# A change to a kernel

A Trainium2 kernel in Tile for eight cores. Each change is traced through the code before it is run; then its result is given, and at the end why.

## The inputs

From the reference program:

~~~python
D_MODEL = 1024
BATCH = 1
SEQ = 256
DEPTH = 2
CTX_LEN = 256
GRID_W = 64
D_FF = 2816
GLA_HEADS = 4
GLA_DK = 128
GLA_DV = 256
GLA_KEY = GLA_HEADS * GLA_DK
GLA_VAL = GLA_HEADS * GLA_DV
GLA_GATE_RANK = 16
GLA_GATE_TEMP = 16.0
GLA_CHUNK = 64
CONV_WIDTH = 1024
MLA_HEADS = 8
MLA_Q_RANK = 512
MLA_KV_RANK = 256
MLA_NOPE = 128
MLA_ROPE = 64
MLA_V = 128
ATTN_BLOCK = 128
ROPE_THETA = 10000.0
N_BRANCH = 3
N_MOD = 9
LN_EPS = 1e-6
DEEPNORM_ALPHA = (2.0 * DEPTH) ** 0.25
DEEPNORM_BETA = (8.0 * DEPTH) ** -0.25
IN_SIZES = (GLA_KEY, GLA_KEY, GLA_VAL, GLA_VAL, GLA_GATE_RANK, GLA_GATE_RANK,
            CONV_WIDTH, CONV_WIDTH, CONV_WIDTH,
            MLA_Q_RANK, MLA_KV_RANK, MLA_ROPE,
            N_BRANCH * D_MODEL)
IN_WIDTH = GLA_KEY * 2 + GLA_VAL * 2 + GLA_GATE_RANK * 2 + CONV_WIDTH * 3 + MLA_Q_RANK + MLA_KV_RANK + MLA_ROPE + N_BRANCH * D_MODEL
kernel_name = "hybrid_gla_shortconv_mla_dit_trunk"
_drawn_inputs = setup_float32
def setup_float32(seed: int = 0) -> dict:
    key = jax.random.key(0)
    ks = jax.random.split(key, 32)
    nrm = lambda k, shape, s: jax.random.normal(k, shape, jnp.float32) * s
    d = D_MODEL
    return {
        "x": nrm(ks[0], (BATCH, SEQ, d), 1.0),
        "c": nrm(ks[1], (BATCH, d), 1.0),
        "ctx": nrm(ks[2], (BATCH, CTX_LEN, d), 1.0),
        "c_ctx": nrm(ks[3], (d,), 1.0),
        "ada_w": nrm(ks[4], (DEPTH, d, N_MOD * d), d ** -0.5),
        "ada_b": nrm(ks[5], (DEPTH, N_MOD * d), 0.01),
        "ln_w": 1.0 + nrm(ks[6], (DEPTH, 3, d), 0.01),
        "ln_b": nrm(ks[7], (DEPTH, 3, d), 0.01),
        "ffn_w13": nrm(ks[8], (DEPTH, 2, d, 2 * D_FF), d ** -0.5),
        "ffn_w2": nrm(ks[9], (DEPTH, 2, D_FF, d), D_FF ** -0.5 * DEEPNORM_BETA),
        "w_in": nrm(ks[10], (DEPTH, d, IN_WIDTH), d ** -0.5),
        "b_gate": nrm(ks[11], (DEPTH, N_BRANCH * d), 0.01),
        "gla_decay_w": nrm(ks[12], (DEPTH, 2, GLA_GATE_RANK, GLA_KEY), GLA_GATE_RANK ** -0.5),
        "gla_decay_b": nrm(ks[13], (DEPTH, 2, GLA_KEY), 0.01),
        "gla_norm": 1.0 + nrm(ks[14], (DEPTH, GLA_VAL), 0.01),
        "gla_proj": nrm(ks[15], (DEPTH, GLA_VAL, d), GLA_VAL ** -0.5),
        "conv_w": nrm(ks[16], (DEPTH, 3, CONV_WIDTH), 3 ** -0.5),
        "conv_proj": nrm(ks[17], (DEPTH, CONV_WIDTH, d), CONV_WIDTH ** -0.5),
        "mla_q_norm": 1.0 + nrm(ks[18], (DEPTH, MLA_Q_RANK), 0.01),
        "mla_w_uq": nrm(ks[19], (DEPTH, MLA_Q_RANK, MLA_HEADS * (MLA_NOPE + MLA_ROPE)), MLA_Q_RANK ** -0.5),
        "mla_kv_norm": 1.0 + nrm(ks[20], (DEPTH, MLA_KV_RANK), 0.01),
        "mla_w_ukv": nrm(ks[21], (DEPTH, MLA_KV_RANK, MLA_HEADS * (MLA_NOPE + MLA_V)), MLA_KV_RANK ** -0.5),
        "mla_proj": nrm(ks[22], (DEPTH, MLA_HEADS * MLA_V, d), (MLA_HEADS * MLA_V) ** -0.5),
        "w_out": nrm(ks[23], (DEPTH, d, d), d ** -0.5 * DEEPNORM_BETA),
    }
def setup_float32(seed=0):
    import zlib
    import numpy as np
    out = dict(_drawn_inputs(seed))
    spreads = {}
    factors = {'ada_b': 4.446,
     'b_gate': 8.0,
     'gla_decay_b': 8.0,
     'gla_norm': 8.0,
     'mla_q_norm': 8.0,
     'mla_w_uq': 2.723,
     'mla_kv_norm': 8.0}
    for name, (base, spread) in spreads.items():
        noise = np.random.default_rng([zlib.crc32(name.encode()), seed]).standard_normal(out[name].shape)
        drawn = base * np.exp(spread * noise) if base else spread * noise
        out[name] = jnp.asarray(drawn.astype(out[name].dtype))
    for name, factor in factors.items():
        out[name] = (out[name] * factor).astype(out[name].dtype)
    return out
def setup_inputs():
    return {k: jnp.asarray(v).astype(jnp.bfloat16) for k, v in setup_float32(0).items()}
~~~

## The kernel

This version passes the check below. Parts that the changes do not touch are left out, as marked.

~~~python
import numpy as np
from concourse import mybir
import concourse.bass as bass
BF = mybir.dt.bfloat16
F32 = mybir.dt.float32
F16 = mybir.dt.float16
U16 = mybir.dt.uint16
I32 = mybir.dt.int32
AF = mybir.ActivationFunctionType
OP = mybir.AluOpType
P = 128
ALL = ("core_a", "core_b", "hbm")
ALPHA = 4.0 ** 0.25
EPS = 1e-6
TOK = 256
OWN = 32
DF = 352
# ... lines 18 to 31 stand in the diff
        "gla_norm": (None, ALL),
        "gla_proj": (None, None, ALL),
        "conv_w": (None, None, ALL),
        "conv_proj": (None, None, ALL),
        "mla_w_uq": (None, None, ALL),
        "mla_w_ukv": (None, None, ALL),
        "mla_proj": (None, None, ALL),
        "w_out": (None, ALL, None),
    }
def _tables():
    i = np.arange(128)
    same = (i[:, None] // 64) == (i[None, :] // 64)
    mf = (same & (i[:, None] <= i[None, :])).astype(np.float32)
    mb = (same & (i[:, None] >= i[None, :])).astype(np.float32)
    t = np.arange(256)
    rows, cols = t // 64, t % 64
    inv = (10000.0 ** (-np.arange(16, dtype=np.float32) / 16)).astype(np.float32)
    tab = np.zeros((128, 256), np.float32)
    for base, pos in ((0, rows), (32, cols)):
# ... lines 51 to 55 left out
    eye = np.eye(128, dtype=np.float32)
    perm = np.concatenate([np.arange(16, 32), np.arange(0, 16), np.arange(48, 64), np.arange(32, 48)])
    rp = np.zeros((128, 128), np.float32)
    rp[:64, :64] = np.eye(64)
    rp[perm, 64 + np.arange(64)] = 1.0
    jj = np.tile(np.eye(64, dtype=np.float32), (2, 2))
    return np.concatenate([eye, mf, mb, tab, rp, jj], axis=1)
def _selectors():
    s = np.zeros((8, 128, 8), np.float32)
    for r in range(8):
        for q in range(8):
            if q // 2 == r // 2:
                s[r, :, q] = 1.0 / 256
    return s
class Kernel:
    def __init__(self, tc, ins, out):
        self.tc, self.nc, self.ins, self.out = tc, tc.nc, ins, out
        self.flip = 0
    def ps(self, dt=F32):
        return self.pp.tile([P, 512 if dt == F32 else 1024], dt, name="ps", tag="ps", bufs=8)
    def wk(self, shape, dt, tag, bufs=2):
        for key, (names, n) in SHARED_TAGS.items():
            if tag in names:
                return self.wp.tile(shape, dt, name=tag, tag=key, bufs=n)
        return self.wp.tile(shape, dt, name=tag, tag=tag, bufs=bufs)
    def mm(self, out, lhsT, rhs, start, stop):
        return self.nc.tensor.matmul(out, lhsT=lhsT, rhs=rhs, start=start, stop=stop, skip_group_check=True)
    def evac(self, out, in_):
        self.flip ^= 1
        if self.flip:
            self.nc.scalar.copy(out, in_)
        else:
            self.nc.vector.tensor_copy(out, in_)
    def send(self, dst, src, pattern, form):
        sem = self.sems.pop(0)
        inc = self.cc.remote_dma_broadcast_einops(dst, src, remote_sem=sem, **{form: pattern})
        self.cc.wait_inc(sem, 16, acquire=[self.sync_ap.get(id(dst), dst)])
    def allgather(self, dst, src):
        self.send(dst, src, "R p f -> S p R f", "repeat")
    def run(self):
        tc, nc, ins = self.tc, self.nc, self.ins
        self.sync_ap = {}
        with tc.sbuf_pool(name="consts", bufs=1) as cp, tc.sbuf_pool(name="weights", bufs=1) as wtp, \
                tc.sbuf_pool(name="work", bufs=2) as wp, tc.psum_pool(name="psum", bufs=8) as pp, tc.tile_pool(name="dram", bufs=1, space=bass.MemoryType.DRAM) as dp:
            self.cp, self.wtp, self.wp, self.pp = cp, wtp, wp, pp
            self.hall = [cp.tile([P, 8, 256], F16, name=f"hall{g}") for g in range(2)]
            self.yr = [cp.tile([P, 8, 256], F16, name=f"yr{g}") for g in range(2)]
# ... lines 103 to 132 stand in the diff
                self.ln_stage(l, 0, g)
            self.load_ffn(l, 1)
# ... lines 135 to 137 left out
            if last:
                self.ln_stage(l, 1, 0)
# ... lines 140 to 194 stand in the diff
        self.glr = []
        for g in range(2):
            t = cp.tile([33, 256], F16, name=f"glr{g}")
            nc.gpsimd.memset(t[32:33, :], 1.0)
            self.glr.append(t)
# ... lines 200 to 203 left out
        for l in range(2):
            t = cp.tile([33, 256], BF, name=f"dw{l}")
            nc.gpsimd.memset(t[:], 0.0)
            for d in range(2):
# ... lines 208 to 235 stand in the diff
            nc.sync.dma_start(out=stg2[b + 6:b + 7, :], in_=ins["gla_norm"][l:l + 1, :])
            nc.sync.dma_start(out=stg2[b + 7:b + 11, :], in_=ins["mla_q_norm"][l].rearrange("(k p) -> k p", p=P))
            nc.sync.dma_start(out=stg2[b + 11:b + 13, :], in_=ins["mla_kv_norm"][l].rearrange("(k p) -> k p", p=P))
        ps = self.ps(BF)
        nc.tensor.transpose(ps[:, 0:26], stg2[:], self.eye[0:26, 0:26])
# ... lines 241 to 312 stand in the diff
        w13 = []
        for h in range(2):
# ... lines 315 to 325 stand in the diff
    def load_mixer(self, l):
        nc, ins, pid = self.nc, self.ins, self.pid
        src = ins["w_in"][l].rearrange("(k p) c -> p k c", p=P)
        hq = (pid // 2) * 128
        segs = {"lat": 6176, "q": hq, "k": hq + 512, "v": pid * 128 + 1024, "r": pid * 128 + 2048,
                "glr": 3072, "z7": pid * 128 + 4128, "z8": pid * 128 + 5152, "z6": pid * 128 + 3104,
                "g0": pid * 128 + 7008, "g1": pid * 128 + 8032, "g2": pid * 128 + 9056}
        w = {}
        def load(s):
# ... lines 335 to 348 stand in the diff
        for s in ("r", "z7", "z8", "z6", "g0", "g1", "g2"):
# ... lines 350 to 415 stand in the diff
        w13, w2 = self.wff[l, i]
        h = self.h[g]
        hid = self.wk([P, 3, 256], F16, "hid")
        for m, rows in enumerate(FF_ROWS):
            ps = self.ps()
            for j in range(2):
                for k in range(8):
# ... lines 423 to 432 stand in the diff
        yr = self.yr[g]
        def bc(v):
            return v.unsqueeze(2).to_broadcast([P, 8, OWN])
        ps = self.ps()
# ... lines 437 to 448 stand in the diff
        mean, ex2 = st[:, 0:32], st[:, 32:64]
# ... lines 450 to 467 stand in the diff
            for k in range(8):
                nc.tensor.transpose(pt[0:OWN, k * 128:(k + 1) * 128], zb[:, k, :], self.eye16[:])
            o = self.wk([OWN, 1024], BF, "outtok", 1)
            nc.vector.tensor_copy(o[:], pt[0:OWN, :])
            self.send(self.fin[:], o[:], "R p f -> S (R p) f", "repeat")
# ... lines 473 to 479 stand in the diff
            nc.vector.tensor_tensor(out=hf[:], in0=hm[:], in1=bc(B1[:, :, g]), op=OP.add)
            nc.scalar.copy(hl[:, 0], hf[:])
            nc.vector.tensor_tensor(out=hl[:, 1], in0=hf[:], in1=hl[:, 0], op=OP.subtract)
        else:
            nc.vector.tensor_tensor(out=hl[:, 0], in0=hm[:], in1=bc(B1[:, :, g]), op=OP.add)
        self.allgather(self.hall[g][:], hl[:, 0].rearrange("p k t -> p (k t)"))
        if s == 0:
            self.latents(l, g, hl)
        hall = self.hall[g]
        self.h[g] = lambda k: hall[:, :, k * OWN:(k + 1) * OWN]
# ... lines 490 to 496 stand in the diff
        nc, w = self.nc, self.wmix[l]
        ps = self.ps()
        for m in range(7):
            mc = 64 if m == 6 else 128
            for k in range(8):
                self.mm(ps[0:mc, m * 64:m * 64 + 64].rearrange("p (s t) -> p s t", s=2), w["lat"][:, k, m * 128:m * 128 + mc], hl[:, :, k, :], k == 0, k == 7)
        lt = self.wk([P, 7, OWN], F32, "l_lt")
        lo = self.wk([P, 7, OWN], F32, "l_t")
        pv = ps[:, 0:448].rearrange("p (m s t) -> p m s t", m=7, s=2)
        nc.scalar.copy(lo[:, 0:6], pv[:, 0:6, 1, :])
# ... lines 507 to 523 stand in the diff
            kc = self.wk([P, OWN], F32, "l_kc")
            nc.vector.tensor_tensor(out=kc[:], in0=rk[:, 0:OWN], in1=self.rown[:], op=OP.mult)
# ... lines 526 to 535 stand in the diff
        self.allgather(self.lat[g][:], ln[:].rearrange("p m s t -> p (m s t)"))
    def project(self, out, w, g):
        h = self.h[g]
        for k in range(8):
            self.mm(out, w[:, k, :], h(k), k == 0, k == 7)
# ... lines 541 to 553 left out
    def gla(self, l, g, full):
# ... lines 555 to 581 left out
        bc = self.ps()
# ... lines 583 to 656 left out
        sq = self.wk([P, 256], BF, "g_sq")
        nc.scalar.activation(sq[:], po[:, 0:256], AF.Square)
        on = self.wk([P, 256], F32, "g_on")
        nc.vector.tensor_scalar(on[:], po[:, 0:256], self.vec2[:, l, 6:7], None, op0=OP.mult)
        ss = self.ps()
        for a in range(2):
            self.mm(ss[:, a:a + 1], sq[:, a * 128:(a + 1) * 128], self.onecol[:], True, True)
        row = self.wk([P, 2], F32, "g_row")
        nc.vector.tensor_copy(row[:], ss[:, 0:2])
        self.allgather(self.stat[l][g][:], row[:])
# ... lines 667 to 676 stand in the diff
            d = self.wk([P, 128], F16, "diag", 4)
            self.nc.vector.tensor_scalar(d[:], self.eye16[:], cols[:, i:i + 1], None, op0=OP.mult)
            self.mm(out[:, i * 128:(i + 1) * 128], self.ones[1][:], d[:], True, True)
    def gla_finish(self, l, g, u):
        nc = self.nc
        pick = self.wk([P, 8, 2], F32, "g_pick")
# ... lines 683 to 691 stand in the diff
        nc.vector.tensor_tensor(out=ub[:], in0=u[:], in1=rs[:, 0:256], op=OP.mult)
        self.allgather(self.br[g][0][:], ub[:])
    def conv(self, l, g):
        nc, w = self.nc, self.wmix[l]
        ps = self.ps()
        self.project(ps[:, 0:256], w["z7"], g)
        self.project(ps[:, 256:512], w["z8"], g)
        z7 = self.wk([P, 256], F32, "c_z7")
# ... lines 700 to 707 left out
        nc.vector.scalar_tensor_tensor(out=t[:], in0=pad[:, 2:258], scalar=self.vec2[:, l, 2:3], in1=t[:], op0=OP.mult, op1=OP.add)
        cb = self.wk([P, 256], F16, "c_cb")
        nc.vector.tensor_tensor(out=cb[:], in0=p6[:, 0:256], in1=t[:], op=OP.mult)
        self.allgather(self.br[g][1][:], cb[:])
    def gates(self, l, g):
        nc, w = self.nc, self.wmix[l]
        sig = self.wk([P, 3, 256], F16, "gateS")
        for j in range(3):
# ... lines 716 to 723 stand in the diff
        self.nc.vector.tensor_tensor(out=lo, in0=src, in1=hi, op=OP.subtract)
    def mla(self, l, g, full):
        nc, w = self.nc, self.wmix[l]
        lat = self.lat[g][:].rearrange("p r (m s t) -> p m s r t", m=7, s=2)
        if g == 1:
            self.kn = self.wk([P, 2, 2, 256], F16, "m_kn", 1)
            self.vv = self.wk([P, 4, 128], F16, "m_vv", 1)
# ... lines 731 to 737 left out
        ps = self.ps()
# ... lines 739 to 768 left out
        for a in range(2):
# ... lines 770 to 779 left out
            nm = self.wk([P, 1], F32, "m_nm")
# ... lines 781 to 795 left out
    def merge(self, l, g, E):
        nc, w = self.nc, self.wmix[l]
        acc = None
        mb = self.wk([P, 256], F16, "mg_mb")
        for n, j in enumerate((1, 0, 2)):
            ps = self.ps()
            for k in range(8):
                self.mm(ps[:, 0:256], w["p%d" % j][:, k, :], self.br[g][j][:, k, :], k == 0, k == 7)
            t = self.wk([P, 256], F32, "mg_t%d" % n)
            nc.vector.tensor_tensor(out=t[:], in0=ps[:, 0:256], in1=E[:, j, :], op=OP.mult)
# ... lines 806 to 811 stand in the diff
~~~

## The check

Each version is built for the chip and then run in the instruction-level simulator with its race detector on. The run must end, and the outputs must be finite and agree with the reference within bounds. A version can fail by a data race, a semaphore race, a deadlock, NaN or inf, wrong values, a read of memory that it has not written, or a refusal by the build. The simulator fills memory that was never written with NaN and refuses most reads of bytes that still belong to an earlier tile. Tile gives a tile its slot at its first write; tiles of one tag take their slots in the order in which the code first writes them, while other ready work may be reordered; a deadlock over slots is found when the kernel is built. The race detector takes semaphore waits and drains, with what follows from them, as order. Queue order serves between TensorE's matmuls and transposes, except in the row-tile case below; on another engine it does not order a compute instruction's write after an earlier compute instruction's read, whatever the distance. It also counts as data races, when nothing orders them, two engines on one PSUM bank and 32-partition quadrant, reads included; two matmuls from different row tiles of one tiling mode into one bank and quadrant; and two Pool instructions in which different Q7 cores both read or both write the same 16 partitions, the cores being counted from each operand's start partition. A wait on an engine's compute instruction covers its earlier compute instructions. Most reads of SBUF or PSUM bytes last written under another tensor's name are refused, padding included.

## Change 1, to the kernel above

~~~diff
--- before.py
+++ after.py
@@ -18,14 +18,13 @@
 CORES = [list(range(8))]
 FF_ROWS = (128, 128, 96)
 SHARED_TAGS = {
-    "f1": ("ffe ffu ln_t1 ln_xc ln_xh ln_hm ln_z ln_hf g_on g_e g_us c_z7 c_t mg_t0 mg_t1 mg_t2 gE m_qc l_lt l_t".split(), 8),
+    "f1": ("ffe ffu ln_t1 ln_xc ln_xw ln_hm ln_z ln_hf g_on g_e g_us c_z7 c_t mg_t0 mg_t1 mg_t2 gE m_qc l_lt l_t".split(), 8),
     "f2": ("g_ab g_gd g_en g_eb g_ke g_qe outtok ln_rq".split(), 6),
     "b1": ("g_vt g_v g_sq c_cb g_ub m_ob mg_mb ln_zb m_vt".split(), 6),
     "b2": ("g_qh g_kd g_kdt m_pr m_pts m_qn m_qr ln_hl".split(), 6),
 }
 def input_shard_spec():
     return {
-        "ada_w": (None, None, ALL),
         "ffn_w2": (None, None, ALL, None),
         "gla_decay_w": (None, None, None, ("core_a", "core_b")),
         "gla_decay_b": (None, None, ("core_a", "core_b")),
@@ -103,30 +102,30 @@
             self.lat = [cp.tile([P, 8, 448], F16, name=f"lat{g}") for g in range(2)]
             self.br = [[cp.tile([P, 8, 256], F16, name=f"br{j}_{g}") for j in range(3)] for g in range(2)]
             self.stat = [[cp.tile([P, 8, 2], F32, name=f"stat{g}") for g in range(2)]] * 2
-            self.mall = [cp.tile([P, 8, 18], F32, name=f"mall{l}") for l in range(2)]
+            self.mall = [cp.tile([P, 8, n], F32, name=f"mall{i}") for i, n in enumerate((4, 14, 18))]
             self.fin = dp.tile([8 * OWN, 1024], BF, name="fin")
             shared = self.hall + self.yr + self.lat + self.br[0] + self.br[1] + self.stat[0] + self.mall + [self.fin]
-            nc.scalar.preload_act_table_set("exp_and_others")
+            nc.scalar.preload_act_table_set("natural_log_exp_and_others")
             with tc.collective(replica_groups=CORES, shared_outs=[t[:] for t in shared], sems=52) as cc:
                 self.cc = cc
                 self.sems = list(cc.sems)
                 self.body()
     def body(self):
+        self.loads = []
+        self.paced = False
         self.setup()
-        self.load_ada(0)
+        self.modulate_first()
         self.load_ffn(0, 0)
-        self.first_tokens()
-        self.mods(0)
-        self.load_mixer(0)
-        self.load_ada(1)
-        self.mods(1)
-        self.stage_vectors()
-        self.modulate_first()
+        self.setup_rest()
+        self.load_mods(1, 0)
+        self.mods(1, 0)
+        self.stage_vector(0, 0)
+        self.stage_vector(0, 1)
+        self.paced = True
         for l in range(2):
             last = l == 1
-            if l == 1:
-                self.load_ffn(1, 0)
-                self.load_mixer(1)
+            if l == 0:
+                self.load_mixer(0)
             for g in (1, 0):
                 self.ffn(l, 0, g)
             for g in (1, 0):
@@ -140,55 +139,126 @@
                 self.ffn(l, 1, 0)
                 self.ln_stage(l, 2, 0, final=True)
             else:
+                self.load_mods(2, 1)
+                self.mods(2, 1)
+                self.stage_vector(0, 2)
+                self.stage_vector(1, 0)
+                self.stage_vector(1, 1)
+                self.stage_vector(1, 2)
                 for g in (1, 0):
                     self.ln_stage(l, 1, g)
+                self.load_ffn(1, 0)
+                self.load_mixer(1)
                 for g in (1, 0):
                     self.ffn(l, 1, g)
                 for g in (1, 0):
                     self.ln_stage(l, 2, g)
+    def load(self, out, in_):
+        d = self.nc.sync.dma_start(out=out, in_=in_)
+        if self.paced and len(self.loads) >= 3:
+            self.tc.add_manual_dep(d.ins, self.loads[-3].ins.name,
+                                   mybir.DependencyInfo(mybir.DependencyClass.Sync, mybir.DependencyReason.DATA), reason="pace loads")
+        self.loads.append(d)
     def setup(self):
         nc, cp, ins = self.nc, self.cp, self.ins
-        self.pid = nc.sync.partition_id()
-        pid = self.pid
         tab = nc.inline_tensor(_tables(), name="tables")
-        sel = nc.inline_tensor(_selectors(), name="selectors")
-        ct = self.wk([P, 896], F32, "ys", 2)
-        nc.sync.dma_start(out=ct[:], in_=tab[:, :])
-        self.sel = cp.tile([P, 8], F32, name="sel")
-        nc.sync.dma_start(out=self.sel[:], in_=sel[bass.ds(pid, 1), :, :].rearrange("a b c -> (a b) c"))
         cst = cp.tile([16, P], BF, name="cst")
         nc.sync.dma_start(out=cst[0:8, :], in_=ins["c"][0, :].rearrange("(k p) -> k p", p=P))
         nc.sync.dma_start(out=cst[8:16, :], in_=ins["c_ctx"][:].rearrange("(k p) -> k p", p=P))
+        ct = self.wk([P, 896], F32, "ys", 2)
+        nc.sync.dma_start(out=ct[:, 0:128], in_=tab[:, 0:128])
+        self.pid = nc.sync.partition_id()
+        pid = self.pid
+        self.load_mods(0, 0)
+        raw = {}
+        for g in (1, 0):
+            src = ins["x" if g == 0 else "ctx"][0]
+            raw[g] = self.br[g][0][:].bitcast(BF).rearrange("p a b -> p (a b)").rearrange("p (a b) -> p a b", a=2)
+            nc.sync.dma_start(out=raw[g], in_=src.rearrange("(a p) f -> p a f", p=P))
+        nc.sync.dma_start(out=ct[:, 128:896], in_=tab[:, 128:896])
+        self.ct, self.tab = ct, tab
         self.eye = cp.tile([P, P], BF, name="eye")
         nc.vector.tensor_copy(self.eye[:], ct[:, 0:128])
-        self.maskf = cp.tile([P, P], U16, name="maskf")
-        self.maskb = cp.tile([P, P], U16, name="maskb")
-        nc.vector.tensor_copy(self.maskf[:], ct[:, 128:256])
-        nc.vector.tensor_copy(self.maskb[:], ct[:, 256:384])
-        self.tri = cp.tile([P, 2, P], F32, name="tri")
-        nc.vector.tensor_scalar(self.tri[:].rearrange("p a b -> p (a b)"), ct[:, 128:384], 1.0 / 16, None, op0=OP.mult)
-        rtab = cp.tile([P, 256], F32, name="rtab")
-        nc.vector.tensor_copy(rtab[:], ct[:, 384:640])
-        self.rtab = rtab[:]
-        self.rp = cp.tile([P, P], F32, name="rp")
-        nc.vector.tensor_copy(self.rp[:], ct[:, 640:768])
-        self.jj = cp.tile([P, P], F32, name="jj")
-        nc.vector.tensor_copy(self.jj[:], ct[:, 768:896])
         self.eye16 = cp.tile([P, P], F16, name="eye16")
         nc.vector.tensor_copy(self.eye16[:], ct[:, 0:128])
-        self.rown = cp.tile([P, OWN], F32, name="rown")
-        nc.sync.dma_start(out=self.rown[:], in_=tab[:, bass.ds(pid * OWN + 384, OWN)])
         self.ones = {}
-        for n, dt in ((1024, F32), (512, F32), (256, F32), (1, F16)):
+        for n, val, dt in ((1024, 1.0 / 1024, BF), (512, 0.5, F16), (256, 1.0, F16), (1, 1.0, F16)):
             t = cp.tile([P, P], dt, name=f"ones{n}")
-            nc.vector.memset(t[:], 1.0 / n)
+            nc.gpsimd.memset(t[:], val)
             self.ones[n] = t
         self.onecol = cp.tile([P, 1], F16, name="onecol")
-        nc.vector.memset(self.onecol[:], 1.0)
+        nc.gpsimd.memset(self.onecol[:], 1.0)
         self.eps = cp.tile([P, 1], F32, name="eps")
         nc.vector.memset(self.eps[:], EPS)
         self.one = cp.tile([P, 1], F32, name="one")
         nc.vector.memset(self.one[:], 1.0)
+        ps = self.ps(BF)
+        nc.tensor.transpose(ps[:, 0:16], cst[:], self.eye[0:16, 0:16])
+        e = cp.tile([P, 16], F32, name="sct_e")
+        s32 = cp.tile([P, 16], F32, name="sct_s")
+        self.sigmoid(e[:], ps[:, 0:16], e[:])
+        nc.vector.tensor_tensor(out=s32[:], in0=ps[:, 0:16], in1=e[:], op=OP.mult)
+        self.sct = cp.tile([P, 2, 16], BF, name="sct")
+        nc.vector.tensor_copy(self.sct[:, 0, :], s32[:])
+        nc.vector.tensor_tensor(out=self.sct[:, 1, :], in0=s32[:], in1=self.sct[:, 0, :], op=OP.subtract)
+        self.vec, self.vecA = [], []
+        self.load_vec(0)
+        self.mod = [cp.tile([P, 72, 2], F32, name=f"mod{l}") for l in range(2)]
+        self.mods(0, 0)
+        for g in (1, 0):
+            xt = self.hall[g]
+            for hf in range(2):
+                ps = self.ps(BF)
+                for k in range(4):
+                    for a in range(2):
+                        nc.tensor.transpose(ps[:, k * 256 + a * 128:k * 256 + a * 128 + 128],
+                                            raw[g][:, a, (4 * hf + k) * 128:(4 * hf + k + 1) * 128], self.eye[:])
+                self.evac(xt[:, 4 * hf:4 * hf + 4, :].rearrange("p a b -> p (a b)"), ps[:])
+    def load_vec(self, l):
+        nc, cp, ins = self.nc, self.cp, self.ins
+        stg = cp.tile([120, P], BF, name=f"stg{l}")
+        nc.sync.dma_start(out=stg[0:72, :], in_=ins["ada_b"][l].rearrange("(k p) -> k p", p=P))
+        nc.sync.dma_start(out=stg[72:96, :], in_=ins["ln_w"][l].rearrange("s (k p) -> (s k) p", p=P))
+        nc.sync.dma_start(out=stg[96:120, :], in_=ins["ln_b"][l].rearrange("s (k p) -> (s k) p", p=P))
+        ps = self.ps(BF)
+        nc.tensor.transpose(ps[:, 0:120], stg[:], self.eye[0:120, 0:120])
+        v = cp.tile([P, 120], F32, name=f"vec{l}")
+        nc.vector.tensor_copy(v[:], ps[:, 0:120])
+        self.vec.append(v)
+        va = cp.tile([P, 48], F32, name=f"vecA{l}")
+        nc.gpsimd.tensor_scalar(va[:], v[:, 72:120], ALPHA, None, op0=OP.mult)
+        self.vecA.append(va)
+    def setup_rest(self):
+        nc, cp, ins, pid, ct, tab = self.nc, self.cp, self.ins, self.pid, self.ct, self.tab
+        sel = nc.inline_tensor(_selectors(), name="selectors")
+        self.xr = [None, None]
+        for g in (1, 0):
+            src = ins["x" if g == 0 else "ctx"][0]
+            o = self.br[g][1][:].bitcast(BF)[0:OWN, 0:4, :].rearrange("p a b -> p (a b)")
+            nc.sync.dma_start(out=o, in_=src[bass.ds(pid * OWN, OWN), :])
+            ps = self.ps(BF)
+            for k in range(8):
+                nc.tensor.transpose(ps[:, k * OWN:(k + 1) * OWN], o[:, k * 128:(k + 1) * 128], self.eye[0:OWN, 0:OWN])
+            xr = self.wk([P, 8, OWN], F32, f"xr{g}", 1)
+            nc.vector.tensor_scalar(xr[:].rearrange("p a b -> p (a b)"), ps[:, 0:256], ALPHA, None, op0=OP.mult)
+            self.xr[g] = xr
+        self.sel = cp.tile([P, 8], F32, name="sel")
+        nc.sync.dma_start(out=self.sel[:], in_=sel[bass.ds(pid, 1), :, :].rearrange("a b c -> (a b) c"))
+        self.maskf = cp.tile([P, P], U16, name="maskf")
+        self.maskb = cp.tile([P, P], U16, name="maskb")
+        nc.gpsimd.tensor_copy(self.maskf[:], ct[:, 128:256])
+        nc.gpsimd.tensor_copy(self.maskb[:], ct[:, 256:384])
+        self.tri = cp.tile([P, 2, P], F32, name="tri")
+        nc.gpsimd.tensor_scalar(self.tri[:].rearrange("p a b -> p (a b)"), ct[:, 128:384], 1.0 / 16, None, op0=OP.mult)
+        rtab = cp.tile([P, 256], F32, name="rtab")
+        nc.gpsimd.tensor_copy(rtab[:], ct[:, 384:640])
+        self.rtab = rtab[:]
+        self.rp = cp.tile([P, P], F32, name="rp")
+        nc.gpsimd.tensor_copy(self.rp[:], ct[:, 640:768])
+        self.jj = cp.tile([P, P], F32, name="jj")
+        nc.gpsimd.tensor_copy(self.jj[:], ct[:, 768:896])
+        self.rown = cp.tile([P, OWN], F32, name="rown")
+        nc.sync.dma_start(out=self.rown[:], in_=tab[:, bass.ds(pid * OWN + 384, OWN)])
         t = cp.tile([P, 2, 2, P], F16, name="at")
         nc.gpsimd.memset(t[:], 0.0)
         self.at = [t, t]
@@ -208,28 +278,9 @@
                 nc.sync.dma_start(out=t[16 * d:16 * d + 16, 128 * d:128 * d + 128], in_=ins["gla_decay_w"][l, d])
             nc.sync.dma_start(out=t[32:33, :], in_=ins["gla_decay_b"][l].rearrange("a b -> (a b)").unsqueeze(0))
             self.dw.append(t)
-        ps = self.ps(BF)
-        nc.tensor.transpose(ps[:, 0:16], cst[:], self.eye[0:16, 0:16])
-        e = cp.tile([P, 16], F32, name="sct_e")
-        s32 = cp.tile([P, 16], F32, name="sct_s")
-        nc.scalar.activation(e[:], ps[:, 0:16], AF.Tanh, scale=0.5)
-        nc.vector.tensor_scalar(s32[:], ps[:, 0:16], 0.5, None, op0=OP.mult)
-        self.sct = cp.tile([P, 2, 16], BF, name="sct")
-        self.silu2(s32[:], e[:], s32[:])
-        nc.vector.tensor_copy(self.sct[:, 0, :], s32[:])
-        nc.vector.tensor_tensor(out=self.sct[:, 1, :], in0=s32[:], in1=self.sct[:, 0, :], op=OP.subtract)
-        self.vec = []
+        self.load_vec(1)
         stg2 = cp.tile([26, P], BF, name="stg2")
         for l in range(2):
-            stg = cp.tile([120, P], BF, name=f"stg{l}")
-            nc.sync.dma_start(out=stg[0:72, :], in_=ins["ada_b"][l].rearrange("(k p) -> k p", p=P))
-            nc.sync.dma_start(out=stg[72:96, :], in_=ins["ln_w"][l].rearrange("s (k p) -> (s k) p", p=P))
-            nc.sync.dma_start(out=stg[96:120, :], in_=ins["ln_b"][l].rearrange("s (k p) -> (s k) p", p=P))
-            ps = self.ps(BF)
-            nc.tensor.transpose(ps[:, 0:120], stg[:], self.eye[0:120, 0:120])
-            v = cp.tile([P, 120], F32, name=f"vec{l}")
-            nc.vector.tensor_copy(v[:], ps[:, 0:120])
-            self.vec.append(v)
             b = 13 * l
             nc.sync.dma_start(out=stg2[b:b + 3, :], in_=ins["conv_w"][l])
             nc.sync.dma_start(out=stg2[b + 3:b + 6, :], in_=ins["b_gate"][l].rearrange("(j c) -> j c", j=3)[:, bass.ds(pid * 128, 128)])
@@ -241,72 +292,78 @@
         self.vec2 = cp.tile([P, 2, 13], F32, name="vec2")
         nc.vector.tensor_copy(self.vec2[:].rearrange("p a b -> p (a b)"), ps[:, 0:26])
         self.nbg = cp.tile([P, 2, 3], F32, name="nbg")
-        nc.vector.tensor_scalar(self.nbg[:], self.vec2[:, :, 3:6], 0.5, None, op0=OP.mult)
-    def silu2(self, out, th, num):
-        self.nc.vector.scalar_tensor_tensor(out=out, in0=th, scalar=1.0, in1=num, op0=OP.add, op1=OP.mult)
-    def rsqrt(self, y, v, tag):
+        nc.vector.tensor_scalar(self.nbg[:], self.vec2[:, :, 3:6], -1.0, None, op0=OP.mult)
+    def sigmoid(self, out, in_, tmp, bias=0.0):
         nc = self.nc
-        shape = list(v.shape)
-        a = self.wk(shape, F32, tag + "_a")
-        b = self.wk(shape, F32, tag + "_b")
-        nc.vector.tensor_scalar(a[:].bitcast(I32), v.bitcast(I32), 1, None, op0=OP.logical_shift_right)
-        nc.vector.tensor_scalar(y.bitcast(I32), a[:].bitcast(I32), -1.0, float(0x5F3759DF), op0=OP.mult, op1=OP.add)
-        for _ in range(3):
-            nc.vector.tensor_tensor(out=a[:], in0=y, in1=y, op=OP.mult)
-            nc.vector.scalar_tensor_tensor(out=b[:], in0=a[:], scalar=-0.5, in1=v, op0=OP.mult, op1=OP.mult)
-            nc.vector.scalar_tensor_tensor(out=y, in0=b[:], scalar=1.5, in1=y, op0=OP.add, op1=OP.mult)
-    def load_ada(self, l):
+        n = in_.shape[0]
+        nc.scalar.activation(tmp, in_, AF.Exp, scale=-1.0, bias=bias)
+        nc.scalar.activation(tmp, tmp, AF.Ln, bias=self.one[0:n])
+        nc.scalar.activation(out, tmp, AF.Exp, scale=-1.0)
+    def rsqrt(self, out, in_, tmp):
+        nc = self.nc
+        nc.scalar.activation(tmp, in_, AF.Ln, bias=self.eps[:])
+        nc.scalar.activation(out, tmp, AF.Exp, scale=-0.5)
+    MODS = ((0, 2, 0), (0, 7, 2048), (1, 9, 0))
+    def load_mods(self, i, l):
+        nc, (_, n, base) = self.nc, self.MODS[i]
+        src = self.ins["ada_w"][l].rearrange("(k p) c -> k p c", p=P)
         self.ada = []
-        src = self.ins["ada_w"][l].rearrange("(k p) c -> k p c", p=P)
+        if i == 0:
+            t = self.yr[0][:].bitcast(BF)
+            self.load(t, src[:, :, bass.ds(self.pid * 256, 256)].rearrange("k p c -> p k c"))
+            self.ada = [t[:, k, :] for k in range(8)]
+            return
         for k in range(8):
             t = self.wtp.tile([P, 1152], BF, name="ada", tag="ada", bufs=2)
-            self.nc.sync.dma_start(out=t[:], in_=src[k])
+            self.load(t[:, 0:n * 128], src[k][:, bass.ds(self.pid * (n * 128) + base, n * 128)])
             self.ada.append(t)
-    def mods(self, l):
-        nc = self.nc
-        ps = self.ps()
+    def mods(self, i, l):
+        nc, (_, n, base) = self.nc, self.MODS[i]
         sct = self.sct[:].rearrange("p s (j k) -> p k s j", j=2)
         acc = self.wk([P, 9, 2, 2], F32, "modacc")
-        accf = acc[:].rearrange("p a b c -> p (a b c)")
-        for k in range(8):
+        accf = acc[:].rearrange("p a b c -> p (a b c)")[:, 0:4 * n]
+        if i == 0:
             ps = self.ps()
-            for c in range(9):
-                self.mm(ps[:, 4 * c:4 * c + 4].rearrange("p (s j) -> p s j", s=2), self.ada[k][:, c * 128:(c + 1) * 128], sct[:, k, :, :], True, True)
-            if k == 0:
-                nc.vector.tensor_copy(accf, ps[:, 0:36])
-            else:
-                nc.vector.tensor_tensor(out=accf, in0=ps[:, 0:36], in1=accf, op=OP.add)
-        m = self.cp.tile([P, 18], F32, name=f"modsrc{l}")
-        nc.vector.tensor_tensor(out=m[:].rearrange("p (c j) -> p c j", j=2), in0=acc[:, :, 0, :], in1=acc[:, :, 1, :], op=OP.add)
-        self.allgather(self.mall[l][:], m[:])
-        md = self.cp.tile([P, 72, 2], F32, name=f"mod{l}")
-        nc.vector.tensor_tensor(out=md[:], in0=self.mall[l][:].rearrange("p r (c j) -> p (r c) j", j=2),
-                                in1=self.vec[l][:, 0:72].unsqueeze(2).to_broadcast([P, 72, 2]), op=OP.add)
-        if l == 0:
-            self.mod = []
-        self.mod.append(md)
+            for c in range(n):
+                for k in range(8):
+                    self.mm(ps[:, 4 * c:4 * c + 4].rearrange("p (s j) -> p s j", s=2), self.ada[k][:, c * 128:(c + 1) * 128], sct[:, k, :, :], k == 0, k == 7)
+            nc.vector.tensor_copy(accf, ps[:, 0:4 * n])
+        else:
+            for k in range(8):
+                ps = self.ps()
+                for c in range(n):
+                    self.mm(ps[:, 4 * c:4 * c + 4].rearrange("p (s j) -> p s j", s=2), self.ada[k][:, c * 128:(c + 1) * 128], sct[:, k, :, :], True, True)
+                if k == 0:
+                    nc.vector.tensor_copy(accf, ps[:, 0:4 * n])
+                else:
+                    nc.vector.tensor_tensor(out=accf, in0=ps[:, 0:4 * n], in1=accf, op=OP.add)
+        m = self.cp.tile([P, 2 * n], F32, name=f"modsrc{i}")
+        nc.vector.tensor_tensor(out=m[:].rearrange("p (c j) -> p c j", j=2), in0=acc[:, 0:n, 0, :], in1=acc[:, 0:n, 1, :], op=OP.add)
+        self.allgather(self.mall[i][:], m[:])
+        c0 = base // 128
+        nc.vector.tensor_tensor(out=self.mod[l][:, c0:c0 + 8 * n], in0=self.mall[i][:].rearrange("p r (c j) -> p (r c) j", j=2),
+                                in1=self.vec[l][:, c0:c0 + 8 * n].unsqueeze(2).to_broadcast([P, 8 * n, 2]), op=OP.add)
     def modv(self, l, m):
         return self.mod[l][:, 8 * m:8 * m + 8, :]
-    def stage_vectors(self):
+    def stage_vector(self, l, s):
         nc, cp = self.nc, self.cp
-        self.sv = {}
-        for l in range(2):
-            for s in range(3):
-                lw = self.vec[l][:, 72 + 8 * s:80 + 8 * s].unsqueeze(2).to_broadcast([P, 8, 2])
-                lb = self.vec[l][:, 96 + 8 * s:104 + 8 * s].unsqueeze(2).to_broadcast([P, 8, 2])
-                G = cp.tile([P, 8, 2], F32, name=f"G{l}{s}")
-                nc.vector.tensor_scalar(G[:], self.modv(l, 3 * s + 2), 1.0 if s == 1 else 0.5, None, op0=OP.mult)
-                W1 = B1 = None
-                if not (l == 1 and s == 2):
-                    nl, nm = (l, 3 * s + 3) if s < 2 else (l + 1, 0)
-                    W1 = cp.tile([P, 8, 2], F32, name=f"W1{l}{s}")
-                    B1 = cp.tile([P, 8, 2], F32, name=f"B1{l}{s}")
-                    t = self.wk([P, 8, 2], F32, "svt")
-                    nc.vector.tensor_scalar(t[:], self.modv(nl, nm + 1), 1.0, None, op0=OP.add)
-                    nc.vector.tensor_tensor(out=W1[:], in0=t[:], in1=lw, op=OP.mult)
-                    nc.vector.tensor_tensor(out=t[:], in0=t[:], in1=lb, op=OP.mult)
-                    nc.vector.tensor_tensor(out=B1[:], in0=t[:], in1=self.modv(nl, nm), op=OP.add)
-                self.sv[l, s] = (G, W1, B1)
+        if (l, s) == (0, 0):
+            self.sv = {}
+        lw = self.vec[l][:, 72 + 8 * s:80 + 8 * s].unsqueeze(2).to_broadcast([P, 8, 2])
+        lb = self.vec[l][:, 96 + 8 * s:104 + 8 * s].unsqueeze(2).to_broadcast([P, 8, 2])
+        G = cp.tile([P, 8, 2], F32, name=f"G{l}{s}")
+        nc.vector.tensor_scalar(G[:], self.modv(l, 3 * s + 2), 1.0 if s == 1 else 0.5, None, op0=OP.mult)
+        W1 = B1 = None
+        if not (l == 1 and s == 2):
+            nl, nm = (l, 3 * s + 3) if s < 2 else (l + 1, 0)
+            W1 = cp.tile([P, 8, 2], F32, name=f"W1{l}{s}")
+            B1 = cp.tile([P, 8, 2], F32, name=f"B1{l}{s}")
+            t = self.wk([P, 8, 2], F32, "svt")
+            nc.vector.tensor_scalar(t[:], self.modv(nl, nm + 1), 1.0, None, op0=OP.add)
+            nc.vector.tensor_tensor(out=W1[:], in0=t[:], in1=lw, op=OP.mult)
+            nc.vector.tensor_tensor(out=t[:], in0=t[:], in1=lb, op=OP.mult)
+            nc.vector.tensor_tensor(out=B1[:], in0=t[:], in1=self.modv(nl, nm), op=OP.add)
+        self.sv[l, s] = (G, W1, B1)
     def load_ffn(self, l, i):
         nc = self.nc
         src = self.ins["ffn_w13"][l, i].rearrange("(k p) c -> p k c", p=P)
@@ -315,11 +372,11 @@
             t = self.wtp.tile([P, 4, 2, DF], BF, name="w13", tag="w13", bufs=3)
             w13.append(t)
             for j in range(2):
-                nc.sync.dma_start(out=t[:, :, j, :], in_=src[:, 4 * h:4 * h + 4, bass.ds(self.pid * DF + 2816 * j, DF)])
+                self.load(t[:, :, j, :], src[:, 4 * h:4 * h + 4, bass.ds(self.pid * DF + 2816 * j, DF)])
         w2 = self.wtp.tile([P, 3, 1024], BF, name="w2", tag="w2", bufs=2)
         s2 = self.ins["ffn_w2"][l, i]
-        nc.sync.dma_start(out=w2[:, 0:2, :], in_=s2[0:256, :].rearrange("(k p) c -> p k c", p=P))
-        nc.sync.dma_start(out=w2[0:96, 2, :], in_=s2[256:352, :])
+        self.load(w2[:, 0:2, :], s2[0:256, :].rearrange("(k p) c -> p k c", p=P))
+        self.load(w2[0:96, 2, :], s2[256:352, :])
         if i == 0 and l == 0:
             self.wff = {}
         self.wff[l, i] = (w13, w2)
@@ -335,14 +392,14 @@
             n = {"glr": 32, "lat": 832}.get(s, 128)
             t = self.wtp.tile([P, 8, n], BF, name="wi_" + s, tag="wi_" + s, bufs=1)
             o = segs[s]
-            nc.sync.dma_start(out=t[:], in_=src[:, :, o:o + n] if isinstance(o, int) else src[:, :, bass.ds(o, n)])
+            self.load(t[:], src[:, :, o:o + n] if isinstance(o, int) else src[:, :, bass.ds(o, n)])
             w[s] = t
         for s in ("lat", "glr", "q", "k", "v"):
             load(s)
         wq = self.wtp.tile([P, 4, 256], BF, name="wq", tag="wq", bufs=1)
-        nc.sync.dma_start(out=wq[:, :, 0:192], in_=ins["mla_w_uq"][l].rearrange("(k p) c -> p k c", p=P))
+        self.load(wq[:, :, 0:192], ins["mla_w_uq"][l].rearrange("(k p) c -> p k c", p=P))
         wkv = self.wtp.tile([P, 2, 256], BF, name="wkv", tag="wkv", bufs=1)
-        nc.sync.dma_start(out=wkv[:], in_=ins["mla_w_ukv"][l].rearrange("(k p) c -> p k c", p=P))
+        self.load(wkv[:], ins["mla_w_ukv"][l].rearrange("(k p) c -> p k c", p=P))
         for b, o in ((0, 16), (16, 0), (32, 48), (48, 32)):
             nc.gpsimd.tensor_copy(wq[:, :, 192 + b:208 + b], wq[:, :, 128 + o:144 + o])
         w["uq"], w["ukv"] = wq, wkv
@@ -350,66 +407,43 @@
             load(s)
         for n, key in enumerate(("gla_proj", "conv_proj", "mla_proj")):
             t = self.wtp.tile([P, 8, 128], BF, name="proj%d" % n, tag="proj%d" % n, bufs=1)
-            nc.sync.dma_start(out=t[:], in_=ins[key][l].rearrange("(k p) c -> p k c", p=P))
+            self.load(t[:], ins[key][l].rearrange("(k p) c -> p k c", p=P))
             w["p%d" % n] = t
         t = self.wtp.tile([P, 1024], BF, name="wout", tag="wout", bufs=1)
-        nc.sync.dma_start(out=t[:], in_=ins["w_out"][l])
+        self.load(t[:], ins["w_out"][l])
         w["out"] = t
         if l == 0:
             self.wmix = {}
         self.wmix[l] = w
-    def first_tokens(self):
-        nc = self.nc
-        self.xr = [None, None]
-        self.xtps = {}
-        raw = {}
-        for g in (1, 0):
-            src = self.ins["x" if g == 0 else "ctx"][0]
-            t = self.br[g][0][:].bitcast(BF).rearrange("p a b -> p (a b)").rearrange("p (a b) -> p a b", a=2)
-            nc.sync.dma_start(out=t, in_=src.rearrange("(a p) f -> p a f", p=P))
-            raw[g] = t
-        for g in (1, 0):
-            src = self.ins["x" if g == 0 else "ctx"][0]
-            o = self.br[g][1][:].bitcast(BF)[0:OWN, 0:4, :].rearrange("p a b -> p (a b)")
-            nc.sync.dma_start(out=o, in_=src[bass.ds(self.pid * OWN, OWN), :])
-            xt = self.hall[g]
-            for hf in range(2):
-                ps = self.ps(BF)
-                for k in range(4):
-                    for a in range(2):
-                        nc.tensor.transpose(ps[:, k * 256 + a * 128:k * 256 + a * 128 + 128],
-                                            raw[g][:, a, (4 * hf + k) * 128:(4 * hf + k + 1) * 128], self.eye[:])
-                self.evac(xt[:, 4 * hf:4 * hf + 4, :].rearrange("p a b -> p (a b)"), ps[:])
-            self.xtps[g] = xt
-            ps = self.ps(BF)
-            for k in range(8):
-                nc.tensor.transpose(ps[:, k * OWN:(k + 1) * OWN], o[:, k * 128:(k + 1) * 128], self.eye[0:OWN, 0:OWN])
-            xr = self.wk([P, 8, OWN], F32, f"xr{g}", 1)
-            nc.vector.tensor_copy(xr[:].rearrange("p a b -> p (a b)"), ps[:, 0:256])
-            self.xr[g] = xr
     def modulate_first(self):
         nc = self.nc
         sc1 = self.cp.tile([P, 8, 2], F32, name="sc1")
         nc.vector.tensor_scalar(sc1[:], self.modv(0, 1), 1.0, None, op0=OP.add)
         self.h = [None, None]
         for g in (1, 0):
-            xt = self.xtps[g]
+            xt = self.hall[g]
             for k in range(8):
                 if k % 2:
                     nc.scalar.activation(xt[:, k, :], xt[:, k, :], AF.Identity, scale=sc1[:, k, g:g + 1], bias=self.mod[0][:, k, g:g + 1])
                 else:
                     nc.vector.tensor_scalar(xt[:, k, :], xt[:, k, :], sc1[:, k, g:g + 1], self.mod[0][:, k, g:g + 1], op0=OP.mult, op1=OP.add)
             self.h[g] = (lambda xt: lambda k: xt[:, k, :])(xt)
-    def partial_out(self, g, lhs, rhs):
+    def partial_out(self, l, s, g, lhs, rhs):
         nc = self.nc
+        G = self.sv[l, s][0]
         ys = self.wk([P, 8, 8, OWN], F16, "ys", 2)
-        for c2 in range(4):
-            ps = self.ps()
-            for c in range(2):
-                n = len(rhs)
-                for q in range(n):
-                    self.mm(ps[:, c * 256:c * 256 + 256], lhs(q, 2 * c2 + c), rhs[q], q == 0, q == n - 1)
-            self.evac(ys[:, :, 2 * c2:2 * c2 + 2, :].rearrange("p s c t -> p c s t"), ps[:].rearrange("p (c s t) -> p c s t", c=2, s=8))
+        n = len(rhs)
+        for c in range(8):
+            if c % 2 == 0:
+                ps = self.ps()
+            o = ps[:, (c % 2) * 256:(c % 2) * 256 + 256]
+            for q in range(n):
+                self.mm(o, lhs(q, c), rhs[q], q == 0, q == n - 1)
+            dst, src = ys[:, :, c, :], o.rearrange("p (s t) -> p s t", s=8)
+            if c % 2:
+                nc.scalar.activation(dst, src, AF.Copy, scale=G[:, c, g:g + 1])
+            else:
+                nc.vector.tensor_scalar(dst, src, G[:, c, g:g + 1], None, op0=OP.mult)
         self.send(self.yr[g][:], ys[:].rearrange("p s c t -> p s (c t)"), "R p S f -> S p R f", "rearrange")
     def ffn(self, l, i, g):
         nc = self.nc
@@ -423,10 +457,10 @@
                     self.mm(ps[0:rows, j * 256:j * 256 + 256], w13[k // 4][:, k % 4, j, m * 128:m * 128 + rows], h(k), k == 0, k == 7)
             e = self.wk([P, 256], F32, "ffe")
             u = self.wk([P, 256], F32, "ffu")
-            nc.scalar.activation(e[0:rows], ps[0:rows, 0:256], AF.Tanh, scale=0.5)
-            self.silu2(u[0:rows], e[0:rows], ps[0:rows, 0:256])
-            nc.vector.scalar_tensor_tensor(out=hid[0:rows, m, :], in0=u[0:rows], scalar=0.5, in1=ps[0:rows, 256:512], op0=OP.mult, op1=OP.mult)
-        self.partial_out(g, lambda q, c: w2[0:FF_ROWS[q], q, c * 128:(c + 1) * 128], [hid[0:FF_ROWS[q], q, :] for q in range(3)])
+            self.sigmoid(e[0:rows], ps[0:rows, 0:256], e[0:rows])
+            nc.vector.tensor_tensor(out=u[0:rows], in0=ps[0:rows, 0:256], in1=e[0:rows], op=OP.mult)
+            nc.vector.tensor_tensor(out=hid[0:rows, m, :], in0=ps[0:rows, 256:512], in1=u[0:rows], op=OP.mult)
+        self.partial_out(l, 2 * i, g, lambda q, c: w2[0:FF_ROWS[q], q, c * 128:(c + 1) * 128], [hid[0:FF_ROWS[q], q, :] for q in range(3)])
     def ln_stage(self, l, s, g, final=False):
         nc = self.nc
         G, W1, B1 = self.sv[l, s]
@@ -437,12 +471,11 @@
         for R in range(8):
             self.mm(ps[:, 0:256], self.eye16[:], yr[:, R, :], R == 0, R == 7)
         y = ps[:, 0:256].rearrange("p (k t) -> p k t", k=8)
-        t1 = self.wk([P, 8, OWN], F32, "ln_t1")
-        nc.vector.tensor_tensor(out=t1[:], in0=y, in1=bc(G[:, :, g]), op=OP.mult)
-        rq = self.wk([P, 2, 8, OWN], F32, "ln_rq")
-        r = rq[:, 0]
-        nc.vector.scalar_tensor_tensor(out=r, in0=self.xr[g][:], scalar=ALPHA, in1=t1[:], op0=OP.mult, op1=OP.add)
-        nc.scalar.activation(rq[:, 1], r, AF.Square)
+        r = self.wk([P, 8, OWN], F32, "ln_t1")
+        nc.vector.tensor_tensor(out=r[:], in0=y, in1=self.xr[g][:], op=OP.add)
+        rq = self.wk([P, 2, 8, OWN], BF, "ln_rq")
+        nc.scalar.copy(rq[:, 0], r[:])
+        nc.vector.tensor_tensor(out=rq[:, 1], in0=r[:], in1=r[:], op=OP.mult)
         st = self.ps()
         for k in range(8):
             self.mm(st[:, 0:64].rearrange("p (a t) -> p a t", a=2), self.ones[1024][:], rq[:, :, k, :], k == 0, k == 7)
@@ -450,18 +483,20 @@
         m2 = self.wk([P, OWN], F32, "ln_m2")
         nc.scalar.activation(m2[:], mean, AF.Square)
         var = self.wk([P, OWN], F32, "ln_var")
-        nc.vector.scalar_tensor_tensor(out=var[:], in0=ex2, scalar=EPS, in1=m2[:], op0=OP.add, op1=OP.subtract)
+        nc.vector.tensor_tensor(out=var[:], in0=ex2, in1=m2[:], op=OP.subtract)
+        nc.vector.tensor_scalar(var[:], var[:], 0.0, None, op0=OP.max)
         rstd = self.wk([P, OWN], F32, "ln_rstd")
-        self.rsqrt(rstd[:], var[:], "ln_nw")
+        self.rsqrt(rstd[:], var[:], rstd[:])
+        rb = rstd[:].unsqueeze(1).to_broadcast([P, 8, OWN])
         xc = self.wk([P, 8, OWN], F32, "ln_xc")
-        nc.vector.tensor_tensor(out=xc[:], in0=r, in1=mean.unsqueeze(1).to_broadcast([P, 8, OWN]), op=OP.subtract)
-        xh = self.wk([P, 8, OWN], F32, "ln_xh")
-        nc.vector.tensor_tensor(out=xh[:], in0=xc[:], in1=rstd[:].unsqueeze(1).to_broadcast([P, 8, OWN]), op=OP.mult)
-        lw = bc(self.vec[l][:, 72 + 8 * s:80 + 8 * s])
-        lb = bc(self.vec[l][:, 96 + 8 * s:104 + 8 * s])
+        nc.vector.tensor_tensor(out=xc[:], in0=r[:], in1=mean.unsqueeze(1).to_broadcast([P, 8, OWN]), op=OP.subtract)
+        lw = bc((self.vec if final else self.vecA)[l][:, (72 if final else 0) + 8 * s:(80 if final else 8) + 8 * s])
+        lb = bc((self.vec if final else self.vecA)[l][:, (96 if final else 24) + 8 * s:(104 if final else 32) + 8 * s])
+        xw = self.wk([P, 8, OWN], F32, "ln_xw")
+        nc.vector.tensor_tensor(out=xw[:], in0=xc[:], in1=lw if final else bc(W1[:, :, g]), op=OP.mult)
         if final:
             z = self.wk([P, 8, OWN], F32, "ln_z")
-            nc.vector.tensor_tensor(out=z[:], in0=xh[:], in1=lw, op=OP.mult)
+            nc.vector.tensor_tensor(out=z[:], in0=xw[:], in1=rb, op=OP.mult)
             zb = self.wk([P, 8, OWN], F16, "ln_zb")
             nc.vector.tensor_tensor(out=zb[:], in0=z[:], in1=lb, op=OP.add)
             pt = self.ps(F16)
@@ -473,7 +508,7 @@
             nc.sync.dma_start(out=self.out[0], in_=self.fin[:])
             return
         hm = self.wk([P, 8, OWN], F32, "ln_hm")
-        nc.vector.tensor_tensor(out=hm[:], in0=xh[:], in1=bc(W1[:, :, g]), op=OP.mult)
+        nc.vector.tensor_tensor(out=hm[:], in0=xw[:], in1=rb, op=OP.mult)
         hl = self.wk([P, 2, 8, OWN], F16, "ln_hl")
         if s == 0:
             hf = self.wk([P, 8, OWN], F32, "ln_hf")
@@ -490,7 +525,8 @@
         if l == 1 and g == 1:
             return
         xr = self.wk([P, 8, OWN], F32, f"xr{g}", 1)
-        nc.gpsimd.tensor_tensor(out=xr[:], in0=xh[:], in1=lw, op=OP.mult)
+        nc.gpsimd.tensor_tensor(out=xr[:], in0=xc[:], in1=rb, op=OP.mult)
+        nc.gpsimd.tensor_tensor(out=xr[:], in0=xr[:], in1=lw, op=OP.mult)
         nc.gpsimd.tensor_tensor(out=xr[:], in0=xr[:], in1=lb, op=OP.add)
         self.xr[g] = xr
     def latents(self, l, g, hl):
@@ -507,17 +543,17 @@
         nc.scalar.copy(lo[0:64, 6], pv[0:64, 6, 1, :])
         nc.vector.tensor_tensor(out=lt[:, 0:6], in0=pv[:, 0:6, 0, :], in1=lo[:, 0:6], op=OP.add)
         nc.vector.tensor_tensor(out=lt[0:64, 6], in0=pv[0:64, 6, 0, :], in1=lo[0:64, 6], op=OP.add)
-        sq = self.wk([P, 6, OWN], F32, "l_t")
-        nc.scalar.activation(sq[:], lt[:, 0:6], AF.Square)
+        sq = self.wk([P, 6, OWN], F16, "l_sq")
+        nc.scalar.activation(sq[:], lt[:, 0:6], AF.Square, scale=1.0 / 16)
         st = self.ps()
         for k in range(6):
             if k < 4:
                 self.mm(st[:, 0:32], self.ones[512][:], sq[:, k, :], k == 0, k == 3)
             else:
                 self.mm(st[:, 32:64], self.ones[256][:], sq[:, k, :], k == 4, k == 5)
-        v = self.wk([P, 64], F32, "l_v")
         rs = self.wk([P, 64], F32, "l_rs")
-        nc.vector.tensor_scalar(v[:], st[:, 0:64], EPS, None, op0=OP.add)
+        self.rsqrt(rs[:], st[:, 0:64], rs[:])
+        nc.vector.tensor_tensor(out=lt[:, 0:6], in0=lt[:, 0:6], in1=self.vec2[:, l, 7:13].unsqueeze(2).to_broadcast([P, 6, OWN]), op=OP.mult)
         rk = self.ps()
         self.mm(rk[:, 0:OWN], (self.jj if g == 1 else self.rp)[0:64, :], lt[0:64, 6], True, True)
         if g == 0:
@@ -526,10 +562,8 @@
             rk = self.ps()
             self.mm(rk[:, 0:OWN], self.jj[:], kc[:], True, True)
         nc.vector.tensor_copy(lt[:, 6], rk[:, 0:OWN])
-        self.rsqrt(rs[:], v[:], "l_nw")
         for i, (a, b) in enumerate(((0, 4), (4, 6))):
             nc.vector.tensor_tensor(out=lt[:, a:b], in0=lt[:, a:b], in1=rs[:, 32 * i:32 * i + 32].unsqueeze(1).to_broadcast([P, b - a, OWN]), op=OP.mult)
-        nc.vector.tensor_tensor(out=lt[:, 0:6], in0=lt[:, 0:6], in1=self.vec2[:, l, 7:13].unsqueeze(2).to_broadcast([P, 6, OWN]), op=OP.mult)
         ln = self.wk([P, 7, 2, OWN], F16, "l_ln")
         nc.scalar.copy(ln[:, :, 0, :], lt[:])
         nc.vector.tensor_tensor(out=ln[:, :, 1, :], in0=lt[:], in1=ln[:, :, 0, :], op=OP.subtract)
@@ -667,10 +701,10 @@
         rp = self.ps()
         self.project(rp[:, 0:256], w["r"], g)
         e = self.wk([P, 256], F32, "g_e")
-        nc.scalar.activation(e[:], rp[:, 0:256], AF.Tanh, scale=0.5)
+        self.sigmoid(e[:], rp[:, 0:256], e[:])
         u = self.wk([P, 256], F32, "g_us")
-        self.silu2(u[:], e[:], rp[:, 0:256])
-        nc.vector.scalar_tensor_tensor(out=u[:], in0=u[:], scalar=0.5, in1=on[:], op0=OP.mult, op1=OP.mult)
+        nc.vector.tensor_tensor(out=u[:], in0=rp[:, 0:256], in1=e[:], op=OP.mult)
+        nc.vector.tensor_tensor(out=u[:], in0=u[:], in1=on[:], op=OP.mult)
         return u
     def spread(self, out, cols):
         for i in range(cols.shape[1]):
@@ -683,9 +717,8 @@
         nc.vector.tensor_tensor(out=pick[:], in0=self.stat[l][g][:], in1=self.sel[:].unsqueeze(2).to_broadcast([P, 8, 2]), op=OP.mult)
         ms = self.wk([P, 2], F32, "g_ms")
         nc.vector.reduce_sum(ms[:], pick[:].rearrange("p r a -> p a r"), axis=mybir.AxisListType.X)
-        nc.vector.tensor_scalar(ms[:], ms[:], EPS, None, op0=OP.add)
         rsc = self.wk([P, 2], F32, "g_rsc")
-        self.rsqrt(rsc[:], ms[:], "g_nw")
+        self.rsqrt(rsc[:], ms[:], rsc[:])
         rs = self.ps()
         self.spread(rs[:, 0:256], rsc[:])
         ub = self.wk([P, 256], F16, "g_ub")
@@ -716,8 +749,7 @@
             ps = self.ps()
             self.project(ps[:, 0:256], w["g%d" % j], g)
             e = self.wk([P, 256], F32, "gE")
-            nc.scalar.activation(e[:], ps[:, 0:256], AF.Tanh, scale=0.5, bias=self.nbg[:, l, j:j + 1])
-            nc.vector.tensor_scalar(sig[:, j, :], e[:], 0.5, 0.5, op0=OP.mult, op1=OP.add)
+            self.sigmoid(sig[:, j, :], ps[:, 0:256], e[:], bias=self.nbg[:, l, j:j + 1])
         return sig
     def split(self, hi, lo, src):
         self.nc.scalar.copy(hi, src)
@@ -806,6 +838,6 @@
             if acc is not None:
                 nc.vector.tensor_tensor(out=mb[:] if n == 2 else t[:], in0=t[:], in1=acc, op=OP.add)
             acc = t[:]
-        self.partial_out(g, lambda q, c: w["out"][:, c * 128:(c + 1) * 128], [mb[:]])
+        self.partial_out(l, 1, g, lambda q, c: w["out"][:, c * 128:(c + 1) * 128], [mb[:]])
 def kernel(tc, ins, outs):
     Kernel(tc, ins, outs[0]).run()
~~~

### Trace

1. Diff, in order.
 - `SHARED_TAGS`: `ln_xh` becomes `ln_xw`. `ada_w` leaves the shard spec.
 - `mall`: three shared tiles of 4, 14 and 18 columns. Another table set is preloaded.
 - `body`: new order; modulations come in three batches; `paced` is set.
 - `load`: manual dependency on the load three back.
 - `setup` / `load_vec` / `setup_rest`: staging in `yr[0]`, `br`, `ct`; `vecA`; xr scaled by ALPHA; constants on Pool; `ones` values and dtypes.
 - `sigmoid` and `rsqrt` by Exp and Ln.
 - `load_mods` / `mods` / `stage_vector`: split.
 - `partial_out`: G applied at evacuation.
 - `ln_stage`, `latents`, `gla_finish`, gates: new arithmetic.

2. Do the batches cover `ada_w`? Without the shard entry it is whole, as `w_in` is when sliced by `pid * 128 + ...`. Batch 0: `pid * 256`, 8 × 256 = 2048 columns, chunks 0–15. Batch 1: `pid * 896 + 2048`, the last core ending at 2048 + 7168 = 9216, chunks 16–71. Batch 2: `pid * 1152`, ending at 9216. The scatter `p r (c j) -> p (r c) j` puts core r's chunk c at r·n + c, added from `c0`: 0..16, 16..72, 0..72. `mall` widths 2n = 4, 14, 18 agree. The accumulator is read only over `0:n`, and ada tiles only over the 896 or 1152 columns loaded. Coverage is exact.

3. Is each modulation staged before use? `modulate_first` reads chunks 0–15, from batch 0. `stage_vector(0, 0)` reads rows 2, 3, 4 and `(0, 1)` reads 5, 6, 7: batch 1. `(0, 2)` needs row 8 and layer 1's rows 0 and 1; it follows `mods(2, 1)`. `partial_out` takes `self.sv[l, s][0]` for (0,0) in ffn, (0,1) in merge and (0,2) in the second ffn, which follows the staging. Layer 1's three are staged in layer 0. `vec[1]` comes from `load_vec(1)` in `setup_rest`, before `mods(2, 1)`. Nothing is read early.

4. Batch 0 lands in `t = self.yr[0][:].bitcast(BF)`, which peers write later. Can a peer's `send(self.yr[g][:], ...)` arrive while this core's matmuls still read? A peer's first ffn needs `h`, hence its `mod[0]`, hence the gathered `mall[0]`, hence this core's `m`, computed after those matmuls. The read precedes the remote write through the receive wait. `raw` in `br[g][0]` and `o` in `br[g][1]` likewise: a peer's gather into br needs this core's `hall[g]`. That comes after `r`, which needs `xr[g]`, the evacuated transpose of `o`, and after the ffn that needs the transposes of `raw`. The order is closed.

5. PSUM in `partial_out`. c=0 fills columns 0:256, DVE evacuates them; c=1 fills 256:512 of the same bank, ACT evacuates; c=2 takes a new tile; c=7 ends the fourth. Does PE write c=1 while DVE reads c=0? Tile serialises same-bank accesses of two engines within a tensor, so the c=1 matmuls wait for that read and the ACT read is ordered as well. The `start` of c=1 clears bits, not data, as the Trainium skill's "PSUM — Partial Sum Buffer" states; the group at 0:256 is finished. Batch 0 in `mods` keeps each c group whole (k 0..7) before the next, in one bank: 8 columns, all written. In `latents`, 0:32 finishes before 32:64 starts. No group is broken.

6. Arithmetic. G multiplies each core's partial before the sum of eight: linear, with index `G[:, c, g:g+1]` on feature chunk c. xr holds ALPHA times the value at first (`ALPHA, None`) and later: `vecA` is columns 72:120 scaled, with lw at 8s and lb at 24+8s. `r = y + xr` is thus the old sum. `xw·rb` equals `xh·W1`, or `xh·lw` at the end with the unscaled `vec`. In `latents`, `Square` with scale 1/16 gives x²/256; 0.5/256 = 1/512 and 1.0/256 are the two means. The weight multiply now precedes the normaliser, but the squares are taken before it. The matrix of 1/1024 is exact in bf16; bf16 rounding of r and r² averages over 1024 features, and `OP.max` with 0 removes a negative variance. `eps` enters once, as the Ln bias, and the old additions are gone.

7. Can `sigmoid` give NaN? Exp(-x), Ln(1+·), Exp(-·). Weights have spread 1/√fan-in and activations are of order one, so the exponent stays small. The gate's bias is `nbg = -b`, giving exp(-x-b). The one-vector is cut to `n` partitions (96 in the third FF row). Exp and Ln are both in `natural_log_exp_and_others` by the Trainium skill's "ScalarE: Activation LUTs".

8. Operand legality. Each DVE two-tensor op has at most one PSUM input: `ps` with e, `ps` with u, y with xr, ex2 with m2, r with mean. Pool's compute reads `ct`, `v`, `xc`, rstd, xr, vecA and `wq`, all SBUF and all starting at partition 0, so in these reads equal Q7 cores meet equal partitions. ACT Copy takes a per-partition scale, which the Trainium skill gives as an operand of ACTIVATE. The matmul pairs with the changed `ones` agree in dtype: BF with `ones[1024]`, F16 with the 512 and 256 matrices.

9. Slots and pacing. ada has two slots and eight loads; load k=2 waits for the matmuls on k=0, which depend on no later load. `load_ffn(1, 0)` makes w13 tiles 4 and 5 with three slots: tile 4 follows tile 1 (first ffn), tile 5 follows tile 2, read by `ffn(0, 1)`, later in code. Does that ffn need anything behind tile 5? It needs tiles 2, 3 and w2 number 1, loaded earlier, and `hall` from `ln_stage(0, 1)`. The paced mixer loads and the Pool copy of `wq` queue behind tile 5, but the ffn needs none of them; other ready work may go ahead. Pacing edges point only to earlier loads. `ct` holds one of two `ys` slots until the Pool copies end, and these wait for its DMA alone. `xc` is held for the late Pool multiply as `xh` was. No cycle.

10. Semaphores: `send` pops one per send; the modulations now take three instead of two. Printed sends come to about 40 against `sems=52`; some mla lines are left out, so the sum is not exact. Space falls: three `ones` lose 256 bytes each and the rsqrt scratch goes; `vecA` adds 384 bytes and `l_sq` 768 against the removed `l_v`.

11. Weighing: no printed line yields a fault. The riskiest new access is the staging of `ada_w` in the shared `yr[0]`; `self.allgather(self.mall[i][:], m[:])`, on which every peer's first ffn rests, closes it. Next is the prefetch of w13 tile 5 ahead of its slot's reader, closed by the absence of a dependency back to it. The forecast is a pass, with residual doubt over the slot order and the unprinted sends.

Verdict before the run: it passes the check (chance of passing: 80 in 100).

### Result

The version passed the check.

## Why change 1 passed

A near version deadlocked:

~~~text
concourse.bass_interp.DeadlockException: Deadlock detected!
Tile ada_277 (needed by I-278, InstDMACopy from kernel.py::157) is waiting for a slot of tag 'ada' (without tag= or offset=, a tile's tag is its name) of pool 'weights' (bufs=2); all of that tag's slots are held by ada_273, ada_275.
If the tiles on a line above must be live at the same time, raise bufs= for their tag or give some of them another tag.
Core 0, ins I-280, InstDMACopy from kernel.py::157 deadlocked waiting for instruction I-278, InstDMACopy from kernel.py::157 to start in instruction I-280
[cut]
~~~

From that version to this one:

~~~diff
--- before.py
+++ after.py
@@ -117,6 +117,6 @@
         self.modulate_first()
         self.load_ffn(0, 0)
+        self.setup_rest()
         self.load_mods(1, 0)
-        self.setup_rest()
         self.mods(1, 0)
         self.stage_vector(0, 0)
~~~

The easiest place to break is the two-slot ring `tag="ada", bufs=2`. `load_mods(1, 0)` writes eight tiles, and the third can take a slot only when the `mods(1, 0)` matmuls on the first are done. Here `self.setup_rest()` is called before `self.load_mods(1, 0)`, so the matmuls that free the slots follow the loads directly in code. Their other operand, `sct`, was made in `setup`. Batch 2 is also an adjacent pair.

The near version put `setup_rest` between the two calls. Its message says that `ada_277` waits for a slot while `ada_273` and `ada_275` hold both, and that I-280 waits for I-278 to start. The holders are released only in `mods(1, 0)`.

The rest of the cycle is cut. Likely those matmuls came behind the transposes of `setup_rest`, whose `ps` tiles must be first written earlier, and the `nc.sync` loads feeding them came behind the blocked ada load.

The earlier passing kernel also had `first_tokens` between `load_ada(0)` and `mods(0)`. So an interposed call does not always deadlock. What protected it is not printed; reordering of ready loads is likely, and its ada loads had no `bass.ds(self.pid ...)` slice.

On a chip. No chip run of this version is shown, and a pass in the simulator leaves that open.

The trace in hindsight. The forecast was right. Step 9 decided it: "load k=2 waits for the matmuls on k=0, which depend on no later load". That holds because no call stands between `load_mods(1, 0)` and `mods(1, 0)`, though the trace did not name the call order as the reason. The result settles step 11's doubts over the slot order and the unprinted sends. The printed sends come to 36, given that layer 1 runs the full mixer and second ffn for g=0 only; an mla gather stands in left-out lines, so step 10's "about 40" is loose for the printed ones alone.

To carry over. When calls move around a load loop with more tiles than slots, check whether the reads that free its slots can start without any load or PSUM tile placed between the loop and those reads.
